# A change to a kernel

A Trainium2 kernel in raw Bass. Each change is traced through the code before it is run; then its result is given, and at the end why.

## The inputs

From the reference program:

~~~python
D_MODEL = 1024
BATCH = 1
SEQ = 256
DEPTH = 1
DEC_BATCH = 8
DEC_SEQ = 4
PAST_LEN = 2048
PAGE_SIZE = 128
D_MIX = D_MODEL
D_ATTN = D_MIX // 2
D_SSM = D_MIX - D_ATTN
HEAD_DIM = 64
N_HEADS = D_ATTN // HEAD_DIM
N_KV_HEADS = 2
GQA_GROUP = N_HEADS // N_KV_HEADS
WINDOW = 128
SSM_GROUP = 16
N_SSM_GROUPS = D_SSM // SSM_GROUP
SSM_STATE = 64
N_EXPERTS = 32
TOP_K = 4
D_FF = D_MODEL
SWIGLU_LIMIT = 7.0
SWIGLU_ALPHA = 1.702
MOE_BLOCK = 128
RMS_EPS = 1e-6
NEG_INF = -1e30
D_KV = N_KV_HEADS * HEAD_DIM
D_IN_PROJ = D_ATTN + 2 * D_KV + D_SSM
kernel_name = 'hymba_swa_sink_s5_moe_step'
~~~

The reference program's inputs, by name, type and shape:

~~~text
x_prompt: float32 [1, 256, 1024]
x_sample: float32 [8, 4, 1024]
cache_k: float32 [1, 8, 128, 2, 64]
cache_v: float32 [1, 8, 128, 2, 64]
state_ssm_re: float32 [1, 8, 32, 64]
state_ssm_im: float32 [1, 8, 32, 64]
norm_mix_g: float32 [1, 1024]
w_in: float32 [1, 1024, 1280]
q_norm_g: float32 [1, 64]
k_norm_g: float32 [1, 64]
attn_sinks: float32 [1, 8]
ssm_lambda_re: float32 [1, 32, 64]
ssm_lambda_im: float32 [1, 32, 64]
ssm_b_re: float32 [1, 32, 64, 16]
ssm_b_im: float32 [1, 32, 64, 16]
ssm_c_re: float32 [1, 32, 16, 64]
ssm_c_im: float32 [1, 32, 16, 64]
ssm_d: float32 [1, 32, 16]
ssm_log_dt: float32 [1, 32]
w_glu: float32 [1, 512, 1024]
b_glu: float32 [1, 1024]
attn_out_norm_g: float32 [1, 512]
ssm_out_norm_g: float32 [1, 512]
w_out: float32 [1, 1024, 1024]
norm_ffn_g: float32 [1, 1024]
w_router: float32 [1, 1024, 32]
b_router: float32 [1, 32]
w_gate_up: float32 [1, 32, 1024, 2048]
b_gate_up: float32 [1, 32, 2048]
w_down: float32 [1, 32, 1024, 1024]
b_down: float32 [1, 32, 1024]
~~~

## The kernel

This version passes the check below. Parts that the changes do not touch are left out, as marked.

~~~python
import numpy as np
import concourse.bass as bass
from concourse import mybir
F32 = mybir.dt.float32
I32 = mybir.dt.int32
U32 = mybir.dt.uint32
ALU = mybir.AluOpType
ACT = mybir.ActivationFunctionType
AX = mybir.AxisListType
P = 128
D = 1024
KT = D // P
NP, NB, NS = 256, 8, 4
NSAMP = NB * NS
T = NP + NSAMP
WIN = 128
DS = 512
CT = DS // P
HD = 64
NG, SG, SS = 32, 16, 64
ST = NG * SS // P
NE, TOPK = 32, 4
SLOTS = 64
HALF = D // 2
MT = 96
# ... lines 26 to 32 left out
FEW = 32
# ... lines 34 to 36 left out
KINDS = ["mid"] * 2 + list(BODY) * ROUNDS + list(LATE) * LATER + ["few"] * 2
# ... lines 38 to 47 left out
SAMPLE_KEYS = NB * WIN + NSAMP
L = 4
NC = T // L
PC = NP // L
# ... lines 52 to 60 left out
def build(nc, a):
# ... lines 62 to 64 left out
    def sb(name, shape, at, dt=F32):
# ... lines 66 to 69 left out
    GU, DN = 0, 65536
# ... lines 71 to 74 left out
    s_p0 = sb("s_p0", [8, P], GU)
    s_p1 = sb("s_p1", [8, 2 * P], GU + 4096)
    pT = sb("pT", [42 * P], GU + 16384)
    sq_a = sb("sq_a", [CT, T], GU)
    r_scan = sb("r_scan", [ST, 2, NC], GU + 40960)
# ... lines 80 to 82 left out
    kT = sb("kT", [T], GU + 58368)
    vT = sb("vT", [T], GU + 59520)
    v_tok = sb("v_tok", [3, P], GU + 60672)
    q_s = sb("q_s", [CT * NSAMP], GU + 62208)
# ... lines 87 to 90 left out
    W1c = sb("W1c", [L, 2, CT, SS], DN + 20480)
    Tz = sb("Tz", [ST, P], DN + 20480)
    G_rot = sb("G_rot", [8, 2, NC], DN + 28672)
    a_h0 = sb("a_h0", [ST, 2, NB], DN + 33280)
# ... lines 95 to 98 left out
    cacheK = sb("cacheK", [NB, WIN], DN + 53248)
    cacheV = sb("cacheV", [NB, P], DN + 57344)
# ... lines 101 to 105 left out
    s_s = sb("s_s", [2, SAMPLE_KEYS], o); o += 9216
    W16 = o; o += 16384
    Hin = r_scan
    w_out = sb("w_out", [CT, D], W16)
    QQ = o
    qT = sb("qT", [CT, T], o); o += 4608
# ... lines 112 to 119 left out
    WK = o
    p1 = sb("p1", [2, T], o); p2 = sb("p2", [2, T], o + 2304)
# ... lines 122 to 126 left out
    c1 = sb("c1", [8, 2, PC], WK)
    c2 = sb("c2", [8, 2, PC], WK + 4096)
    v16 = [sb(f"v16_{k}", [ST, 2, SG], WK + 2048 + 4096 * k) for k in range(2)]
    w_rot = sb("w_rot", [8, 2, NC], WK + 8192)
# ... lines 131 to 134 left out
    ident = sb("ident", [P], o); o += 512
# ... lines 136 to 143 left out
    mask_p = sb("mask_p", [2 * P], o)
    mask_s = sb("mask_s", [SAMPLE_KEYS], o + 1024); o += 6144
    cols = sb("cols", [N_COLS], o); o += 352
    h0 = sb("h0", [ST, 2, NB], o); o += 1024
    h_last = sb("h_last", [ST, 2, NB + 1], o); o += 1152
    st_mx = sb("st_mx", [24], o); st_neg = sb("st_neg", [18], o + 96)
# ... lines 150 to 223 left out
    banks = nc.alloc_psum_tensor("banks", [P, 8 * 512], F32)
    pb = [banks[:, 512 * k:512 * k + 512] for k in range(8)]
# ... lines 226 to 228 left out
    def S(name):
        if name not in sems:
            sems[name] = nc.alloc_semaphore(name)
        return sems[name]
# ... lines 233 to 263 left out
        eng.wait_ge(S(who + "_order"), order[who])
    def col(k, n=P):
        return cols[0:n, k:k + 1]
# ... lines 267 to 274 stand in the diff
    for kind, _, _ in TURNS:
        PT_AT.append(at)
        at += 1 if kind == "n" else 4
    assert at == 42
# ... lines 279 to 351 left out
    def y_piece(copy, j, t, *how):
        rows = slice(32 * t, 32 * t + 32)
        copy(yT[32 * j:32 * j + 32, :, t:T:L], pb[j][rows, 0:CT * NC].rearrange("p (q c) -> p q c", q=CT), *how).then_inc(
# ... lines 355 to 366 left out
    VALUES_AT = (4, 7, 5)
    @block.sync
    def _(sp):
# ... lines 370 to 401 left out
        sp.dma_start(a["new_k"][:], kT[:, P:T]).then_inc(S("out_done"), 16)
        sp.dma_start(a["new_v"][:], vT[:, P:T]).then_inc(S("out_done"), 16)
        sp.wait_ge(S("cache_in"), 32)
        sp.dma_start(a["roll_k"][:], cacheK[:, :, NS:WIN]).then_inc(S("out_done"), 16)
        sp.dma_start(a["roll_v"][:], cacheV[NS:WIN]).then_inc(S("out_done"), 16)
# ... lines 407 to 411 left out
        sp.wait_ge(S("x_ready"), 2)
# ... lines 413 to 416 left out
        sp.wait_ge(S("hlast_ready"), 2)
        sp.dma_start(a["h_last"][:], h_last[:]).then_inc(S("out_done"), 16)
# ... lines 419 to 451 left out
    def _(pe):
        def mm(out, lhsT, rhs, start, stop, **kw):
            return nc.tensor.matmul(out, lhsT, rhs, start=start, stop=stop, **kw)
        def row_sums():
            pe.wait_ge(S("ones_in"), 16)
            for k in range(KT):
                q = k % 4
                pe.wait_ge(S("xsq_ready"), k + 1)
                last = mm(pb[4][NE * q:NE * q + NE, 0:T], ones[:, 0:NE], xsq[:, k], k < 4, k >= 4,
                          tile_position=(0, NE * q))
# ... lines 462 to 481 left out
        def head_sums(i):
# ... lines 483 to 485 left out
            if i >= 2:
                pe.wait_ge(S("vs_ready"), i - 1)
            mm(pb[SUM_BANK[i]][:, 0:T], block_ones[:], qsq[:], True, True).then_inc(S("qk_sum"), 1)
        pe.wait_ge(S("const_in"), 96)
        for i in range(6):
            pe.wait_ge(wq_in[i // 2], 16)
            if i >= 2:
                pe.wait_ge(S("proj_free"), i - 1)
            for k in range(KT):
                last = mm(pb[5 + i % 2][:, 0:T], w_in[:, 4 + i, k], xg[:, k], k == 0, k == KT - 1)
                if i and k == 3:
                    head_sums(i - 1)
            last.then_inc(S("proj_done"), 1)
# ... lines 499 to 515 stand in the diff
                t = 8 * half + n
                q, j = t // 4, t % 4
                for x in range(2):
                    f = 256 * n + NC * x
# ... lines 520 to 526 stand in the diff
                for x in range(2):
                    for j in range(4):
                        last = mm(pb[7][32 * j:32 * j + 32, q * P:(q + 1) * P], bT[:, x, q, 32 * j:32 * j + 32],
                                  V[:, 4 * q + j, x, 0:L, :].rearrange("p d c -> p (d c)"), x == 0, x == 1,
                                  tile_position=(0, 32 * j))
            last.then_inc(S("k_ready"), 1)
        def outputs(j):
            for q in range(CT):
                t = 4 * q + j
                out = pb[j][:, q * NC:(q + 1) * NC]
                mm(out, Tz[:, t], U4[:, j, q], True, False)
                for x in range(2):
                    last = mm(out, V[:, t, x, 1:L + 1, :].rearrange("p d c -> p (d c)"), Hin[:, t, x], False, x == 1)
            last.then_inc(S("y_done"), 1)
        def busy(bank, src, n):
# ... lines 542 to 576 stand in the diff
            for i in range(1 if kind == "n" else 4):
                if kind == "p0":
                    src = s_p0[:, 4 * kv + i]
                elif kind == "p1":
                    src = s_p1[:, 4 * kv + i, part * P:(part + 1) * P]
                elif kind == "s":
                    src = s_s[:, kv, (4 * part + i) * WIN:(4 * part + i + 1) * WIN]
                else:
                    src = s_s[:, kv, NB * WIN:]
                m = src.shape[1]
                last = pe.transpose(bank[0:m, i * P:(i + 1) * P], src, ident[:])
            last.then_inc(S("pt_turned"), 1)
        def values(n):
            bank = pb[VALUES_AT[n]]
# ... lines 591 to 613 stand in the diff
            pe.wait_ge(S("un_ready"), CT)
            src = b_gu[:].rearrange("p (g b k) -> p b g k", b=2, k=2)
            dst = pb[0].rearrange("p (g i k) -> p i g k", i=2, k=2)
            for i in range(2):
                for b in range(2):
                    last = mm(dst[HD * b:HD * b + HD, i], ident[:, i:P:2], src[:, b], True, True,
                              tile_position=(0, HD * b))
# ... lines 621 to 644 stand in the diff
            if m >= 4:
                pe.wait_ge(S("xmid_ready"), m - 3)
            for k in range(CT):
                last = mm(pb[4 + m % 4][:, 0:T], w_out[:, k, m * P:(m + 1) * P], aT[:, k], k == 0, k == CT - 1)
            last.then_inc(S("outA_done"), 1)
        pe.wait_ge(S("wout_in"), 16)
        pe.wait_ge(S("tz_ready"), 16 * 16)
# ... lines 652 to 658 stand in the diff
        outputs(0)
        pe.wait_ge(S("asq_ready"), 4)
        mm(pb[3][:, 0:T], ones[:], sq_a[:, 0], True, True).then_inc(S("asum_ready"), 1)
        outputs(1)
# ... lines 663 to 669 stand in the diff
            m = n // 2 + CT * (n % 2)
            if n >= 4:
                pe.wait_ge(S("ga_ready" if n % 2 == 0 else "th_glu"), n // 2 - 1)
# ... lines 673 to 683 left out
        for i in range(2):
            for q in range(4):
                last = mm(pb[6][NE * q:NE * q + NE, i * P:(i + 1) * P],
                          b_dn[:].rearrange("p (e k) -> p k e", k=KT)[:, 2 * q + i], ident[:], True, True,
                          tile_position=(0, NE * q))
        last.then_inc(S("bias_turned"), 1)
        def router_part(h):
            def square(q):
                pe.wait_ge(S("x2sq_ready"), 4 * h + q + 1)
                return mm(pb[4][NE * q:NE * q + NE, 0:T], ones[:, 0:NE], x2sq[:, q], h == 0, h == 1,
                          tile_position=(0, NE * q))
# ... lines 695 to 727 left out
        for u in range(6):
            t, half = u // 2, u % 2
# ... lines 730 to 755 left out
        def first_gather():
            pe.wait_ge(S("oh_ready"), 1)
            for part in range(2):
# ... lines 759 to 765 left out
                last.then_inc(S("first_half" if part == 0 else "gathered"), 1)
# ... lines 767 to 841 left out
        def combine_last():
# ... lines 843 to 845 left out
            for c, banks_at, added in LAST_PARTS:
                for h in range(2):
                    q = 2 * h + c // 2
                    rows = slice(FEW * q, FEW * q + FEW)
                    last = mm(pair[banks_at][:, 512 * h:512 * h + T], ye_s[rows, (c % 2) * P:(c % 2 + 1) * P], gT_s[rows],
                              not added, True, tile_position=(FEW * q, 0))
                last.then_inc(S("comb_done"), 1)
        def down(w, s, kind, after, s_after, j, fill):
            def wide_part(c):
# ... lines 855 to 858 left out
                for kk in range(2):
                    f = 2 * c + kk
                    for h in range(2):
                        last = mm(pb[4][SLOTS * h:SLOTS * h + SLOTS, :], hT[:, f % 4, f // 4],
                                  dn_ring[2 * j + f // 4][:, f % 4, h * HALF:(h + 1) * HALF], f == 0, f == KT - 1,
                                  tile_position=(0, SLOTS * h))
                return last
            def slim_part(c):
# ... lines 867 to 874 left out
                for kk in range(2):
                    f = 2 * c + kk
                    for q in range(4):
                        last = mm(pb[7][FEW * q:FEW * q + FEW, 0:2 * P], hT_s[:, f % 4, f // 4],
                                  dn_ring[2 * j + f // 4][:, f % 4, q * 2 * P:(q + 1) * 2 * P], f == 0, f == KT - 1,
                                  tile_position=(0, FEW * q))
# ... lines 881 to 902 left out
        def combine(p, w, s, kind, halves=(0, 1)):
# ... lines 904 to 909 left out
            for half in halves:
                if half and kind != "mid":
                    pe.wait_ge(S("acc_done"), p * 4 + 2)
                if kind != "few":
                    for n in range(2):
# ... lines 915 to 917 left out
                        for h in range(2):
                            rows = slice(SLOTS * h, SLOTS * h + SLOTS)
# ... lines 920 to 922 left out
                if kind != "mid":
                    for n in range(2):
                        for q in (n, n + 2):
                            rows = slice(FEW * q, FEW * q + FEW)
# ... lines 927 to 929 left out
        def gate_bias(halves):
            pe.wait_ge(S("gT_ready"), 1)
            pe.wait_ge(S("bias_ready"), 2)
            for i in halves:
                for n in range(2):
                    if i:
                        pe.wait_ge(S("acc_done"), n + 1)
                    for h in range(2):
                        q = 2 * h + n
                        rows = slice(NE * q, NE * q + NE)
                        last = mm(pb[(2, 6)[n] + h][:, 0:T], bdnT[rows, i * P:(i + 1) * P], gT[rows], True, True,
                                  tile_position=(NE * q, 0))
# ... lines 942 to 1018 left out
    def _(act):
        A = nc.scalar.activation
# ... lines 1021 to 1030 left out
        for k in range(4, KT):
            A(xg[:, k], xT[:, k], ACT.Copy, scale=col(C_GMIX + k)).then_inc(S("xg_half"), 1)
# ... lines 1033 to 1049 left out
        A(sumT[:], pb[4][:, 0:T], ACT.Copy).then_inc(S("r2sum_ready"), 1)
# ... lines 1051 to 1053 left out
        A(V[:, :, 0, 0], cT[:, 0], ACT.Copy).then_inc(S("v_zero_ready"), 1)
        A(V[:, :, 1, 0], cT[:, 1], ACT.Copy, scale=-1.0).then_inc(S("v_zero_ready"), 1)
        for x, sign in ((0, 1.0), (1, -1.0)):
            for rows, c in HALVES:
                A(v16[0][rows, :, x], cT[rows, x, :, c], ACT.Copy, scale=sign).then_inc(S("v_zero_ready"), 1)
        rsqrt(r_mix[:], ms[:], r_mix[:], [("ms_ready", 1)], "r_mix_ready")
        def place_power(d):
            act.wait_ge(S("v_power"), d + 1)
            for rows, c in HALVES:
                A(V[rows, :, :, d + 1, c], v16[(d + 1) % 2][rows], ACT.Copy).then_inc(S("v_zero_ready"), 1)
        def scan_factors():
# ... lines 1065 to 1069 left out
            last.then_inc(S("r_scan_ready"), 1)
        scan_factors()
        def place_inputs(j):
            act.wait_ge(S("un_ready"), CT)
            rows = slice(32 * j, 32 * j + 32)
            for tau in range(L):
                A(U4[32 * tau:32 * tau + 32, j], uN[rows, :, tau], ACT.Copy).then_inc(S("u_ready"), 1)
        for i in range(5):
            act.wait_ge(S("proj_done"), i + 1)
            bank = pb[5 + i % 2][:, 0:T]
            if i:
                act.wait_ge(S("qk_sum"), i)
            A(qsq[:], bank, ACT.Square).then_inc(S("sq_ready"), 1)
            A(qT[:, i] if i < 4 else kT[:], bank, ACT.Copy, scale=col(C_GQ if i < 4 else C_GK)).then_inc(
                S("proj_free"), 1)
# ... lines 1085 to 1088 left out
        for heads in (slice(0, CT), slice(CT, CT + 1)):
            rsqrt(vv[:, heads], vv[:, heads], vv[:, heads], [("vs_ready", heads.stop)], "rq_ready")
        place_power(3)
        def place_b(x):
            act.wait_ge(S("bt_turned"), x + 1)
            if x == 0:
# ... lines 1095 to 1101 stand in the diff
        act.wait_ge(S("qk_ready"), 1)
# ... lines 1103 to 1109 stand in the diff
                pieces = [(s_p0[:, i], i) for i in range(8)]
            elif n == 1:
                pieces = [(s_p1[:, i], 8 + i) for i in range(8)]
            else:
                pieces = [(s_s[:, n - 2], 14 + n)]
            act.wait_ge(S("neg_ready"), 1 if n < 2 else 2)
            for k, (ap, i) in enumerate(pieces):
                last = A(ap, ap, ACT.Exp, bias=st_neg[:, i:i + 1], accum_out=st_sum[:, i:i + 1])
            last.then_inc(S("exp_done"), 1)
        def weights(n):
            if n == 0:
                pieces = [(s_p0[:, i], i) for i in range(8)]
            elif n == 1:
                pieces = [(s_p1[:, i], 8 + i) for i in range(8)]
            else:
                pieces = [(s_s[:, n - 2], 14 + n)]
            act.wait_ge(S("sum_inv"), min(n, 2) + 1)
            for ap, i in pieces:
                last = A(ap, ap, ACT.Copy, scale=st_sum[:, i:i + 1])
            last.then_inc(S("p_ready"), 1)
        def sink_part(cols_of):
            A(st_snk[:, cols_of], st_snk[:, cols_of], ACT.Exp).then_inc(S("exp_done"), 1)
        def place_weights(n):
            act.wait_ge(S("pt_turned"), n + 1)
            kind = TURNS[n][0]
            rows, width = (NSAMP, P) if kind == "n" else (P, 512)
            A(pT[0:rows, PT_AT[n] * P:PT_AT[n] * P + width], pb[5 + n % 2][0:rows, 0:width], ACT.Copy).then_inc(
                S("pt_ready"), 1)
        softmax_part(0)
        sink_part(slice(0, 8))
        softmax_part(1)
# ... lines 1141 to 1155 stand in the diff
        for n in range(3):
            act.wait_ge(S("pv_ready"), n + 1)
            w = P if n < 2 else NSAMP
            rows = pb[VALUES_AT[n]][:, 0:4 * w].rearrange("p (i q) -> p i q", i=4)
            if n < 2:
                A(sq_a[:, :, n * P:n * P + w], rows, ACT.Square).then_inc(S("asq_ready"), 1)
            for i in range(CT):
                last = A(aT[:, i, n * P:n * P + w], rows[:, i], ACT.Copy, scale=col(C_GATT + i))
            last.then_inc(S("a_part_ready"), 1)
            if n == 2:
                A(sq_a[:, :, n * P:n * P + w], rows, ACT.Square).then_inc(S("asq_ready"), 1)
        for j in range(4):
            act.wait_ge(S("y_done"), j + 1)
            for t in range(2):
                y_piece(A, j, t, ACT.Copy)
# ... lines 1171 to 1198 left out
        A(sumT[:], pb[4][:, 0:T], ACT.Copy).then_inc(S("r2sum_ready"), 1)
        rsqrt(rt[0:MT], rt[0:MT], rt[0:MT], [("x2v_ready", 2)], "rt_ready")
        act.wait_ge(S("bias_turned"), 2)
        A(bdnT[:], pb[6][:, 0:2 * P], ACT.Copy).then_inc(S("bias_ready"), 1)
        XB = (0, 1, 2, 3, 6, 7)
        act.wait_ge(S("outB_done"), KT)
        for u in range(6):
# ... lines 1206 to 1208 left out
            half = x_tok[u // 2][0:MT, (u % 2) * HALF:(u % 2 + 1) * HALF]
# ... lines 1210 to 1215 left out
        def act_gathered(g):
            act.wait_ge(S("gathered"), g + 1)
            A(gath[:], pb[5][:], ACT.Copy).then_inc(S("gath_ready"), 1)
        def act_turned(g):
            act.wait_ge(S("xe_turned"), g + 1)
            A(xe[:].rearrange("p c h s -> p (c h s)"), pb[6][:], ACT.Copy).then_inc(S("xe_ready"), 1)
        def act_gates(b):
            act.wait_ge(S("g_turned"), b + 1)
            A(gT[:], pb[7][:, 0:T], ACT.Copy).then_inc(S("gT_ready"), 1)
        def act_gate(e):
            act.wait_ge(S("g_acc"), e + 1)
            A(blocks_out(raw[:, 0]), blocks_in(pb[0]), ACT.Copy).then_inc(S("g_copied"), 1)
# ... lines 1228 to 1230 left out
        def act_result(p):
            act.wait_ge(S("dn_used"), p * 4 + 4)
            A(ye[:], pb[4][:], ACT.Copy, scale=0.5).then_inc(S("ye_ready"), 1)
        def act_gathered_s(g):
            act.wait_ge(S("gather_s"), g * 2 + 1)
            A(gath_s[:], pb[7][:, 0:2 * P], ACT.Copy).then_inc(S("copied_s"), 1)
        def act_turned_s(g):
            act.wait_ge(S("gather_s"), g * 2 + 2)
            A(xe_s[:].rearrange("p c q s -> p (c q s)"), pb[7][:, 2 * P:4 * P], ACT.Copy).then_inc(S("copied_s"), 1)
        def act_gates_s(s):
            act.wait_ge(S("g_turned_s"), s + 1)
            A(gT_s[:], pb[6][:, 0:T], ACT.Copy).then_inc(S("gT_s_ready"), 1)
        def act_raw_s(p):
            act.wait_ge(S("gu_used"), p * 8 + 8)
            A(blocks_out(raw_s[:]), blocks_in(pb[5]), ACT.Copy).then_inc(S("raw_s_ready"), 1)
# ... lines 1246 to 1248 left out
        def act_result_s(p):
            act.wait_ge(S("dn_used"), p * 4 + 4)
            A(ye_s[:], pb[7][:, 0:2 * P], ACT.Copy, scale=0.5).then_inc(S("ye_s_ready"), 1)
# ... lines 1252 to 1319 left out
    def _(dve):
        X = nc.vector
        def link(ins):
            ordered(dve, "dve", ins)
# ... lines 1324 to 1338 left out
        link(X.scalar_tensor_tensor(out=ta, in0=tb, scalar=-TWO_PI_HI, in1=ta, op0=ALU.mult, op1=ALU.add))
        link(X.scalar_tensor_tensor(out=ta, in0=tb, scalar=-TWO_PI_LO, in1=ta, op0=ALU.mult, op1=ALU.add))
# ... lines 1341 to 1351 left out
        X.scalar_tensor_tensor(out=ta, in0=are, scalar=-1.0, in1=l_re, op0=ALU.add, op1=ALU.mult)
        X.scalar_tensor_tensor(out=ang, in0=are, scalar=-1.0, in1=l_im, op0=ALU.add, op1=ALU.mult)
# ... lines 1354 to 1370 left out
        def row_product(src, re, im, d):
# ... lines 1372 to 1374 left out
            X.tensor_tensor(W1c[:, d, 1], W1c[:, d, 1], bb_tmp[:, 0], ALU.add).then_inc(S("w1c_ready"), 1)
# ... lines 1376 to 1383 left out
        for c in range(CT):
            X.tensor_tensor(uN[:, c].rearrange("p l c -> p c l"), pb[c][:, 0:T].rearrange("p (c l) -> p c l", l=L),
                            r_mix[:].rearrange("p (c l) -> p c l", l=L), ALU.mult).then_inc(S("un_ready"), 1)
        def power(d):
            if d == 0:
                dve.wait_ge(S("v_zero_ready"), 6)
            else:
                dve.wait_ge(S("v_power"), d)
            if d >= 2:
                dve.wait_ge(S("v_zero_ready"), 6 + 2 * (d - 1))
# ... lines 1394 to 1400 left out
            X.tensor_tensor(dst[:, :, 1], o1[:, :, 1], o2[:, :, 0], ALU.subtract).then_inc(S("v_power"), 1)
# ... lines 1402 to 1430 left out
        def angle_table(half, steps=range(6)):
            tiles = slice(8 * half, 8 * half + 8)
            if half == 0 and steps[0] == 0:
                dve.wait_ge(S("u_ready"), 16)
            def grid8(ap):
                return ap.rearrange("p t (a b) -> p t a b", a=8)
            def slow(x):
                return wide(f_tab[:, x, tiles], 3, 8)
            def fast(x):
                return wide(e_tab[:, x, tiles, 0:8], 2, 8)
            o1, o2 = [grid8(c[:].rearrange("p t x c -> p (t x c)")[:, 0:8 * PC].rearrange("p (t c) -> p t c", t=8))
                      for c in (c1, c2)]
            for step in steps:
                if step == 0:
                    X.tensor_tensor(grid8(E[:, 0, tiles]), slow(0), fast(0), ALU.mult)
                elif step == 1:
                    X.tensor_tensor(o1, slow(1), fast(1), ALU.mult)
                elif step == 2:
                    X.tensor_tensor(grid8(E[:, 1, tiles]), slow(1), fast(0), ALU.mult)
                elif step == 3:
                    link(X.tensor_tensor(o2, slow(0), fast(1), ALU.mult))
                elif step == 4:
# ... lines 1453 to 1490 stand in the diff
        def weight_sums(done, part):
            dve.wait_ge(S("exp_done"), done)
# ... lines 1493 to 1520 stand in the diff
            link(X.tensor_tensor(st_snk[:, 8:16], sink8, st_neg[:, 8:16], ALU.subtract))
# ... lines 1522 to 1528 stand in the diff
            X.tensor_scalar(st_neg[:, 16:18], st_neg[:, 16:18], -1.0, None, ALU.mult).then_inc(S("neg_ready"), 1)
        def norm_finish(bank, dst, n, eps, ready, signal):
            dve.wait_ge(S(ready), 1)
            X.tensor_scalar(dst, pb[bank][:, 0:T], 1 / n, eps, ALU.mult, ALU.add).then_inc(S(signal), 1)
# ... lines 1533 to 1540 left out
        def xmid(m):
            dve.wait_ge(S("outA_done"), m + 1)
            if m:
                dve.wait_ge(S("xmid_ready"), m)
            link(X.tensor_tensor(v_rot[:, 1], pb[4 + m % 4][:, 0:T], v_rot[:, 0], ALU.mult))
            X.tensor_tensor(xT[:, m], xT[:, m], v_rot[:, 1], ALU.add).then_inc(S("xmid_ready"), 1)
        def head_mean(i):
            dve.wait_ge(S("qk_sum"), i + 1)
            X.scalar_tensor_tensor(out=vv[:, i], in0=pb[(7, 4, 7, 4, 7)[i]][:, 0:T], scalar=1 / HD, in1=ms[:],
                                   op0=ALU.mult, op1=ALU.add).then_inc(S("vs_ready"), 1)
# ... lines 1551 to 1566 left out
        powers(f_tab, 1, 1, 1)
        head_mean(3)
# ... lines 1569 to 1600 stand in the diff
        link(X.tensor_tensor(sq_a[:, 2], sq_a[:, 2], sq_a[:, 3], ALU.add))
        X.tensor_tensor(sq_a[:, 0], sq_a[:, 0], sq_a[:, 2], ALU.add).then_inc(S("asq_ready"), 1)
        for j in range(4):
            dve.wait_ge(S("y_done"), j + 1)
            for t in range(2, 4):
# ... lines 1606 to 1618 stand in the diff
            dve.wait_ge(S("th_glu"), c + 1)
            X.scalar_tensor_tensor(out=uT[:, c], in0=v_glu(1, c), scalar=1.0, in1=v_glu(0, c), op0=ALU.add,
# ... lines 1621 to 1624 left out
        X.tensor_reduce(fold[:], ident[:].rearrange("p (j c) -> p c j", j=4), AX.X, ALU.add)
# ... lines 1626 to 1632 left out
        for kind in ("many", "mid", "few"):
            at = [p for p in range(2, NE) if KINDS[p] == kind]
            while at:
# ... lines 1636 to 1638 left out
                at, r = at[n:], r + n
# ... lines 1640 to 1667 left out
        X.tensor_tensor(ex4[M], v8[M, :, 0:TOPK], wide(v8[M, :, 0], 2, TOPK), ALU.subtract).then_inc(S("top_ready"), 1)
# ... lines 1669 to 1679 left out
        link(X.scalar_tensor_tensor(out=Q, in0=pb[4][M, 0:3 * NE].rearrange("p (t e) -> p t e", t=3), scalar=1.0,
                                    in1=sel[M], op0=ALU.add, op1=ALU.mult))
# ... lines 1682 to 1704 left out
        def hidden(p, w, s, x):
            at = (w + s) * 4
            dve.wait_ge(S("gu_used"), p * 8 + 8)
            X.tensor_copy(blocks_out(raw[:, 1]), blocks_in(pb[1])).then_inc(S("l_copied"), 1)
            for part, dst in enumerate((hg, hl)):
                bias = b_gu[:, bass.ds(x * 16 + 8 * part, 8)].rearrange("p (h c) -> p c h", h=2)
                dve.wait_ge(S("h_turned"), w * 2 + (part + 1))
                X.tensor_tensor(dst[:], pb[2 + part].rearrange("p (c h s) -> p c h s", c=4, h=2), wide(bias, 3, SLOTS),
                                ALU.add).then_inc(S("h_step"), 1)
            dve.wait_ge(S("h_step"), at + 1)
# ... lines 1715 to 1725 left out
        def hidden_s(s, passes, x):
            at = passes * 4
# ... lines 1728 to 1759 left out
        link(X.scalar_tensor_tensor(out=key[:], in0=cnt[:], scalar=float(SLOTS), in1=ids, op0=ALU.mult, op1=ALU.subtract))
# ... lines 1761 to 1849 left out
        link(item_slots(dve.snap(y_reg, min_val=0, max_val=NE - 1), 0))
# ... lines 1851 to 1918 left out
    heads = np.concatenate([(4 * (p // HD) + i) * HD + p % HD for i in range(4)])
    tokens = np.concatenate([x["x_prompt"].reshape(NP, D), x["x_sample"].reshape(NSAMP, D)])
    w_in = x["w_in"][0]
    att, kv = DS, 2 * HD
# ... lines 1923 to 1929 left out
        rows = np.repeat(v.reshape(CT, 8, SS), SG, axis=1)
# ... lines 1931 to 1989 left out
~~~

## The check

Each version is built for the chip and then run in the instruction-level simulator with its race detector on. The run must end, and the outputs must be finite and agree with the reference within bounds. A version can fail by a data race, a semaphore race, a deadlock, NaN or inf, wrong values, a read of memory that it has not written, or a refusal by the build. The simulator fills memory that was never written with NaN and refuses most reads of bytes that still belong to an earlier tile.

## Change 1, to the kernel above

~~~diff
--- before.py
+++ after.py
@@ -267,8 +267,8 @@
     def wide(ap, axis, n):
         shape = list(ap.shape)
         return ap.unsqueeze(axis).to_broadcast(shape[:axis] + [n] + shape[axis:])
-    SCORES = [("p0", 0, 0), ("p0", 1, 0), ("p1", 0, 0), ("p1", 0, 1), ("p1", 1, 0), ("p1", 1, 1),
-              ("s", 0, 0), ("s", 0, 1), ("n", 0, 0), ("s", 1, 0), ("s", 1, 1), ("n", 1, 0)]
+    SCORES = [("p0", 0), ("p1", 0), ("p1", 1), ("s", 0), ("s", 1), ("n", 0)]
+    SCORE_BANKS = ((4, 7), (5, 6))
     TURNS = [("p0", 0, 0), ("p0", 1, 0), ("p1", 0, 0), ("p1", 0, 1), ("p1", 1, 0), ("p1", 1, 1),
              ("s", 0, 0), ("s", 0, 1), ("n", 0, 0), ("s", 1, 0), ("s", 1, 1), ("n", 1, 0)]
     PT_AT, at = [], 0
@@ -499,17 +499,17 @@
         def turn_b(x):
             if x == 0:
                 pe.wait_ge(S("w1c_ready"), 1)
-                pe.wait_ge(S("vs_ready"), 4)
-            else:
-                pe.wait_ge(S("bt_ready"), 2)
+                pe.wait_ge(S("un_ready"), CT)
             for q in range(CT):
-                last = pe.transpose(pb[4][0:SS, q * P:(q + 1) * P], W1c[:, 0, x, q], ident[:])
+                last = pe.transpose(pb[1 + x][0:SS, q * P:(q + 1) * P], W1c[:, 0, x, q], ident[:])
             last.then_inc(S("bt_turned"), 1)
         def inputs(half):
             if half == 0:
                 pe.wait_ge(S("w1_in"), 16 * 8 * L)
                 pe.wait_ge(S("u_ready"), 16)
                 pe.wait_ge(S("bias_ready"), 1)
+                pe.wait_ge(S("v_tok_ready"), 3)
+                pe.wait_ge(S("bt_ready"), 4)
             else:
                 pe.wait_ge(S("x_free"), 1)
             for n in range(8):
@@ -520,7 +520,7 @@
                     last = mm(four[:, f:f + NC], W1[:, j, x, q], U4[:, j, q], True, True)
             last.then_inc(S("x_ready"), 1)
         def kernels():
-            pe.wait_ge(S("v_tok_ready"), 3)
+            pe.wait_ge(S("score_used"), 6)
             pe.wait_ge(S("v_zero_ready"), 6 + 2 * (L - 1))
             pe.wait_ge(S("bt_ready"), 4)
             for q in range(CT):
@@ -542,35 +542,41 @@
             for _ in range(n):
                 mm(pb[bank][:, 0:src.shape[1]], ident[:], src, True, True)
         def score(n):
-            kind, kv, part = SCORES[n]
-            bank = pb[5 + n % 2]
+            kind, part = SCORES[n]
             if n >= 2:
                 pe.wait_ge(S("score_used"), n - 1)
             elif n == 0:
-                pe.wait_ge(S("proj_free"), 5)
+                pe.wait_ge(S("vs_ready"), 5)
                 pe.wait_ge(S("qk_ready"), 2)
             else:
+                pe.wait_ge(S("proj_free"), 5)
                 pe.wait_ge(S("v_ready"), 1)
-            rows = slice(HD * kv, HD * kv + HD)
+            if kind == "s":
+                pe.wait_ge(S("qs_ready"), 1)
+                pe.wait_ge(S("cache_in"), 32)
+            def heads(width, lhsT, rhs):
+                for kv in range(2):
+                    rows = slice(HD * kv, HD * kv + HD)
+                    last = mm(pb[SCORE_BANKS[n % 2][kv]][:, width], lhsT(rows), rhs(rows), True, True,
+                              tile_position=(HD * kv, 0))
+                return last
             if kind == "p0":
                 for i in range(4):
-                    last = mm(bank[:, i * P:(i + 1) * P], qT[rows, i, 0:P], kT[rows, 0:P], True, True)
+                    last = heads(slice(i * P, (i + 1) * P), lambda r: qT[r, i, 0:P], lambda r: kT[r, 0:P])
             elif kind == "p1":
                 for i in range(2):
-                    last = mm(bank[:, i * 2 * P:(i + 1) * 2 * P], qT[rows, 2 * part + i, P:2 * P], kT[rows, 0:2 * P],
-                              True, True)
+                    last = heads(slice(i * 2 * P, (i + 1) * 2 * P), lambda r: qT[r, 2 * part + i, P:2 * P],
+                                 lambda r: kT[r, 0:2 * P])
             elif kind == "s":
-                pe.wait_ge(S("qs_ready"), 1)
-                pe.wait_ge(S("cache_in"), 32)
-                last = mm(bank[:], q_s[rows], cacheK[rows, 4 * part:4 * part + 4, :], True, True)
+                last = heads(slice(0, 512), lambda r: q_s[r], lambda r: cacheK[r, 4 * part:4 * part + 4, :])
             else:
-                last = mm(bank[:, 0:NSAMP], q_s[rows], kT[rows, NP:T], True, True)
+                last = heads(slice(0, NSAMP), lambda r: q_s[r], lambda r: kT[r, NP:T])
             last.then_inc(S("score_ready"), 1)
         def turn(n):
             kind, kv, part = TURNS[n]
             bank = pb[5 + n % 2]
             if n < 2:
-                pe.wait_ge(S("score_used"), 12)
+                pe.wait_ge(S("score_used"), 6)
             else:
                 pe.wait_ge(S("pt_ready"), n - 1)
             pe.wait_ge(S("p_ready"), {"p0": 1, "p1": 2, "s": 3 + kv, "n": 3 + kv}[kind])
@@ -591,23 +597,23 @@
             pe.wait_ge(S("pt_ready"), (2, 6, 12)[n])
             if n == 1:
                 pe.wait_ge(S("kd_ready"), 1)
-            for kv in range(2):
-                out = bank[HD * kv:HD * kv + HD, :]
-                d = slice(HD * kv, HD * kv + HD)
-                at = [PT_AT[k] * P for k, u in enumerate(TURNS) if u[1] == kv]
-                if n == 0:
-                    last = mm(out, v_tok[:, 0, d], pT[:, at[0]:at[0] + 512], True, True, tile_position=(0, HD * kv))
-                elif n == 1:
-                    for b in range(2):
-                        last = mm(out, v_tok[:, b, d], pT[:, at[1 + b]:at[1 + b] + 512], b == 0, b == 1,
-                                  tile_position=(0, HD * kv))
-                else:
-                    pe.wait_ge(S("cache_in"), 32)
-                    for b in range(NB):
-                        f = at[3 + b // 4] + (b % 4) * P
-                        mm(out[:, 0:P], cacheV[:, b, d], pT[:, f:f + P], b == 0, False, tile_position=(0, HD * kv))
-                    last = mm(out[:, 0:P], v_tok[0:NSAMP, 2, d], pT[0:NSAMP, at[5]:at[5] + P], False, True,
-                              tile_position=(0, HD * kv))
+            at = [[PT_AT[k] * P for k, u in enumerate(TURNS) if u[1] == kv] for kv in range(2)]
+            def heads(columns, lhsT, rhs, start, stop):
+                for kv in range(2):
+                    last = mm(bank[HD * kv:HD * kv + HD, 0:columns], lhsT(slice(HD * kv, HD * kv + HD)), rhs(at[kv]), start,
+                              stop, tile_position=(0, HD * kv))
+                return last
+            if n == 0:
+                last = heads(512, lambda d: v_tok[:, 0, d], lambda f: pT[:, f[0]:f[0] + 512], True, True)
+            elif n == 1:
+                for b in range(2):
+                    last = heads(512, lambda d: v_tok[:, b, d], lambda f: pT[:, f[1 + b]:f[1 + b] + 512], b == 0, b == 1)
+            else:
+                pe.wait_ge(S("cache_in"), 32)
+                for b in range(NB):
+                    heads(P, lambda d: cacheV[:, b, d],
+                          lambda f: pT[:, f[3 + b // 4] + (b % 4) * P:f[3 + b // 4] + (b % 4 + 1) * P], b == 0, False)
+                last = heads(P, lambda d: v_tok[0:NSAMP, 2, d], lambda f: pT[0:NSAMP, f[5]:f[5] + P], False, True)
             last.then_inc(S("pv_ready"), 1)
         def turn_gate_bias():
             pe.wait_ge(S("late_in"), 48)
@@ -621,24 +627,25 @@
             last.then_inc(S("bias_turned"), 1)
         turn_b(0)
         turn_gate_bias()
-        for n in range(6):
+        for n in range(2):
             score(n)
-        pe.wait_ge(S("vs_ready"), 5)
         for t, (f, n) in enumerate(TT):
-            pe.transpose(pb[7][0:n, t * P:(t + 1) * P], vT[:, f:f + n], ident[:]).then_inc(S("v_turned"), 1)
+            pe.transpose(pb[3][0:n, t * P:(t + 1) * P], vT[:, f:f + n], ident[:]).then_inc(S("v_turned"), 1)
         turn_b(1)
-        for n in range(6, 12):
+        for n in range(2, 4):
             score(n)
         inputs(0)
+        for n in range(4, 6):
+            score(n)
+        inputs(1)
         kernels()
-        for n in range(2):
-            turn(n)
-        inputs(1)
-        for n in range(2, 6):
+        for n in range(6):
             turn(n)
         values(0)
+        for n in range(6, 9):
+            turn(n)
         values(1)
-        for n in range(6, 12):
+        for n in range(9, 12):
             turn(n)
         values(2)
         def out_a(m):
@@ -652,7 +659,8 @@
         pe.wait_ge(S("a_part_ready"), 3)
         out_a(0)
         pe.wait_ge(S("asq_ready"), 3)
-        out_a(1)
+        for m in range(1, 4):
+            out_a(m)
         pe.wait_ge(S("x_free"), 2)
         pe.wait_ge(S("v_zero_ready"), 6 + 2 * L)
         pe.wait_ge(S("hin_ready"), 2)
@@ -663,7 +671,7 @@
         outputs(2)
         pe.wait_ge(S("av_ready"), 1)
         outputs(3)
-        for m in range(2, KT):
+        for m in range(4, KT):
             out_a(m)
         pe.wait_ge(S("wglu_in"), 16)
         for n in range(2 * CT):
@@ -1095,7 +1103,7 @@
                 act.wait_ge(S("cleared"), 3)
             for h in range(2):
                 A(bT[SS * h:SS * h + SS, x].rearrange("p q (j h c) -> p h (q j) c", h=2, c=SG)[:, h],
-                  pb[4][0:SS].rearrange("p (j h c) -> p h j c", h=2, c=SG)[:, h], ACT.Copy).then_inc(S("bt_ready"), 1)
+                  pb[1 + x][0:SS].rearrange("p (j h c) -> p h j c", h=2, c=SG)[:, h], ACT.Copy).then_inc(S("bt_ready"), 1)
         place_b(0)
         act.wait_ge(S("bias_turned"), 1)
         A(b_gu[:], pb[0][:], ACT.Copy).then_inc(S("bias_ready"), 1)
@@ -1103,7 +1111,7 @@
         A(q_s[:].rearrange("p (i q) -> p i q", i=CT), qT[:, :, NP:T], ACT.Copy).then_inc(S("qs_ready"), 1)
         act.wait_ge(S("v_turned"), 3)
         for t, (f, n) in enumerate(TT):
-            A(v_tok[0:n, t], pb[7][0:n, t * P:(t + 1) * P], ACT.Copy).then_inc(S("v_tok_ready"), 1)
+            A(v_tok[0:n, t], pb[3][0:n, t * P:(t + 1) * P], ACT.Copy).then_inc(S("v_tok_ready"), 1)
         place_b(1)
         def softmax_part(n):
             if n == 0:
@@ -1141,15 +1149,15 @@
         sink_part(slice(8, 16))
         weights(0)
         weights(1)
+        for n in range(6):
+            place_weights(n)
         softmax_part(2)
         softmax_part(3)
         sink_part(slice(16, 18))
+        weights(2)
+        weights(3)
         act.wait_ge(S("k_ready"), 1)
         A(taps[:].rearrange("p q c -> p (q c)"), pb[7], ACT.Copy).then_inc(S("kd_ready"), 1)
-        for n in range(6):
-            place_weights(n)
-        weights(2)
-        weights(3)
         for n in range(6, 12):
             place_weights(n)
         act.wait_ge(S("tz_ready"), 16 * 16)
@@ -1453,38 +1461,41 @@
                     X.tensor_tensor(grid8(E[:, 0, tiles]), grid8(E[:, 0, tiles]), o1, ALU.subtract)
                 else:
                     link(X.tensor_tensor(grid8(E[:, 1, tiles]), grid8(E[:, 1, tiles]), o2, ALU.add))
-        def recur(half):
+        def recur(half, steps):
             tiles = slice(8 * half, 8 * half + 8)
             x = four.rearrange("p (t f) -> p t f", t=8)[:, :, 0:2 * NC].rearrange("p t (x c) -> p t x c", x=2)
             cos, sin = wide(E[:, 0, tiles], 2, 2), wide(E[:, 1, tiles], 2, 2)
-            dve.wait_ge(S("x_ready"), half + 1)
-            if half:
-                dve.wait_ge(S("hlast_ready"), 1)
-            else:
-                dve.wait_ge(S("v_zero_ready"), 6 + 2 * L)
-            X.tensor_tensor(c1[:], x[:, :, :, 0:PC], cos, ALU.mult)
-            X.tensor_tensor(c2[:], x[:, :, :, 0:PC], sin, ALU.mult)
-            X.tensor_tensor(w_rot[:, :, :, PC:NC], x[:, :, :, PC:NC], a_h0[:, tiles], ALU.add).then_inc(S("x_free"), 1)
-            dve.wait_ge(S("x_free"), half + 1)
-            X.tensor_tensor(w_rot[:, :, 0, 0:PC], c1[:, :, 0], c2[:, :, 1], ALU.add)
-            link(X.tensor_tensor(w_rot[:, :, 1, 0:PC], c1[:, :, 1], c2[:, :, 0], ALU.subtract))
-            if half == 0:
-                dve.wait_ge(S("r_scan_ready"), 1)
-            link(X.tensor_tensor_scan(G_rot[:].rearrange("p t x c -> p (t x c)"),
-                                      r_scan[:, tiles].rearrange("p t x c -> p (t x c)"),
-                                      w_rot[:].rearrange("p t x c -> p (t x c)"), 0.0, ALU.mult, ALU.add))
-            if half == 0:
-                weight_sums(7, slice(16, 18))
-            g = G_rot[:, :, :, 0:PC]
-            X.tensor_tensor(c1[:], g, cos, ALU.mult)
-            link(X.tensor_tensor(c2[:], g, sin, ALU.mult))
-            m, e = PC - 1, slice(PC - 1, PC)
-            X.tensor_copy(Hin[:, tiles, :, PC:NC], h0[:, tiles])
-            X.tensor_tensor(Hin[:, tiles, 0, 1:PC], c1[:, :, 0, 0:m], c2[:, :, 1, 0:m], ALU.subtract)
-            X.tensor_tensor(Hin[:, tiles, 1, 1:PC], c1[:, :, 1, 0:m], c2[:, :, 0, 0:m], ALU.add).then_inc(S("hin_ready"), 1)
-            X.tensor_tensor(h_last[:, tiles, 0, 0:1], c1[:, :, 0, e], c2[:, :, 1, e], ALU.subtract)
-            X.tensor_tensor(h_last[:, tiles, 1, 0:1], c1[:, :, 1, e], c2[:, :, 0, e], ALU.add)
-            X.tensor_copy(h_last[:, tiles, :, 1:NB + 1], G_rot[:, :, :, PC:NC]).then_inc(S("hlast_ready"), 1)
+            if "turn" in steps:
+                dve.wait_ge(S("x_ready"), half + 1)
+                if half:
+                    dve.wait_ge(S("hlast_ready"), 1)
+                X.tensor_tensor(c1[:], x[:, :, :, 0:PC], cos, ALU.mult)
+                X.tensor_tensor(c2[:], x[:, :, :, 0:PC], sin, ALU.mult)
+                X.tensor_tensor(w_rot[:, :, :, PC:NC], x[:, :, :, PC:NC], a_h0[:, tiles], ALU.add).then_inc(
+                    S("x_free"), 1)
+            if "scan" in steps:
+                dve.wait_ge(S("x_free"), half + 1)
+                X.tensor_tensor(w_rot[:, :, 0, 0:PC], c1[:, :, 0], c2[:, :, 1], ALU.add)
+                link(X.tensor_tensor(w_rot[:, :, 1, 0:PC], c1[:, :, 1], c2[:, :, 0], ALU.subtract))
+                if half == 0:
+                    dve.wait_ge(S("r_scan_ready"), 1)
+                link(X.tensor_tensor_scan(G_rot[:].rearrange("p t x c -> p (t x c)"),
+                                          r_scan[:, tiles].rearrange("p t x c -> p (t x c)"),
+                                          w_rot[:].rearrange("p t x c -> p (t x c)"), 0.0, ALU.mult, ALU.add))
+            if "back" in steps:
+                g = G_rot[:, :, :, 0:PC]
+                if half == 0:
+                    dve.wait_ge(S("v_zero_ready"), 6 + 2 * L)
+                X.tensor_tensor(c1[:], g, cos, ALU.mult)
+                link(X.tensor_tensor(c2[:], g, sin, ALU.mult))
+                m, e = PC - 1, slice(PC - 1, PC)
+                X.tensor_copy(Hin[:, tiles, :, PC:NC], h0[:, tiles])
+                X.tensor_tensor(Hin[:, tiles, 0, 1:PC], c1[:, :, 0, 0:m], c2[:, :, 1, 0:m], ALU.subtract)
+                X.tensor_tensor(Hin[:, tiles, 1, 1:PC], c1[:, :, 1, 0:m], c2[:, :, 0, 0:m], ALU.add).then_inc(
+                    S("hin_ready"), 1)
+                X.tensor_tensor(h_last[:, tiles, 0, 0:1], c1[:, :, 0, e], c2[:, :, 1, e], ALU.subtract)
+                X.tensor_tensor(h_last[:, tiles, 1, 0:1], c1[:, :, 1, e], c2[:, :, 0, e], ALU.add)
+                X.tensor_copy(h_last[:, tiles, :, 1:NB + 1], G_rot[:, :, :, PC:NC]).then_inc(S("hlast_ready"), 1)
         def skip_selector():
             link(X.tensor_reduce(c_sel[:], ident[:].rearrange("p (j c) -> p c j", j=4), AX.X, ALU.add))
             link(X.tensor_tensor(d_sel[:], wide(cols[:, C_D:C_D + CT], 2, 32), wide(c_sel[:], 1, CT), ALU.mult))
@@ -1493,28 +1504,30 @@
             link(X.tensor_tensor(st_sum[:, part], st_sum[:, part], st_snk[:, part], ALU.add))
             X.reciprocal(st_sum[:, part], st_sum[:, part]).then_inc(S("sum_inv"), 1)
         def masked_scores(n):
-            kind, kv, part = SCORES[n]
-            bank = pb[5 + n % 2]
+            kind, part = SCORES[n]
             dve.wait_ge(S("score_ready"), n + 1)
             if n == 0:
                 dve.wait_ge(S("mask_in"), 32)
             sc = HD ** -0.5
-            if kind == "p0":
-                ops = [(s_p0[:, 4 * kv + i], bank[:, i * P:(i + 1) * P], mask_p[:, P:2 * P], 4 * kv + i) for i in range(4)]
-            elif kind == "p1":
-                ops = [(s_p1[:, 4 * kv + 2 * part + i], bank[:, i * 2 * P:(i + 1) * 2 * P], mask_p[:],
-                        8 + 4 * kv + 2 * part + i) for i in range(2)]
-            elif kind == "s":
-                f = part * 512
-                ops = [(s_s[:, kv, f:f + 512], bank[:], mask_s[:, f:f + 512], 16 + 3 * kv + part)]
-            else:
-                ops = [(s_s[:, kv, NB * WIN:], bank[:, 0:NSAMP], mask_s[:, NB * WIN:], 18 + 3 * kv)]
-            for out, ps, mask, k in ops:
-                last = X.tensor_tensor_reduce(out, ps, mask, sc, -3e38, ALU.add, ALU.max, st_mx[:, k:k + 1])
+            for kv in range(2):
+                bank = pb[SCORE_BANKS[n % 2][kv]]
+                if kind == "p0":
+                    ops = [(s_p0[:, 4 * kv + i], bank[:, i * P:(i + 1) * P], mask_p[:, P:2 * P], 4 * kv + i)
+                           for i in range(4)]
+                elif kind == "p1":
+                    ops = [(s_p1[:, 4 * kv + 2 * part + i], bank[:, i * 2 * P:(i + 1) * 2 * P], mask_p[:],
+                            8 + 4 * kv + 2 * part + i) for i in range(2)]
+                elif kind == "s":
+                    f = part * 512
+                    ops = [(s_s[:, kv, f:f + 512], bank[:], mask_s[:, f:f + 512], 16 + 3 * kv + part)]
+                else:
+                    ops = [(s_s[:, kv, NB * WIN:], bank[:, 0:NSAMP], mask_s[:, NB * WIN:], 18 + 3 * kv)]
+                for out, ps, mask, k in ops:
+                    last = X.tensor_tensor_reduce(out, ps, mask, sc, -3e38, ALU.add, ALU.max, st_mx[:, k:k + 1])
             last.then_inc(S("score_used"), 1)
         def maxima_prompt():
             sink8 = cols[:, C_SINK:C_SINK + 8]
-            dve.wait_ge(S("score_used"), 6)
+            dve.wait_ge(S("score_used"), 3)
             X.tensor_tensor(st_neg[:, 0:8], st_mx[:, 0:8], sink8, ALU.max)
             link(X.tensor_tensor(st_neg[:, 8:16], st_mx[:, 8:16], sink8, ALU.max))
             X.tensor_tensor(st_snk[:, 0:8], sink8, st_neg[:, 0:8], ALU.subtract)
@@ -1522,7 +1535,7 @@
             X.tensor_scalar(st_neg[:, 0:16], st_neg[:, 0:16], -1.0, None, ALU.mult).then_inc(S("neg_ready"), 1)
         def maxima_sample():
             sink2 = cols[:, C_SINK + 8:C_SINK + 10]
-            dve.wait_ge(S("score_used"), 12)
+            dve.wait_ge(S("score_used"), 6)
             link(X.tensor_reduce(st_mx[:, 22:24], st_mx[:, 16:22].rearrange("p (k j) -> p k j", k=2), AX.X, ALU.max))
             link(X.tensor_tensor(st_neg[:, 16:18], st_mx[:, 22:24], sink2, ALU.max))
             link(X.tensor_tensor(st_snk[:, 16:18], sink2, st_neg[:, 16:18], ALU.subtract))
@@ -1569,32 +1582,32 @@
         powers(f_tab, 1, 2, 2)
         powers(f_tab, 1, 4, 3)
         sample_start()
+        angle_table(0, range(0, 3))
         head_mean(4)
         dve.wait_ge(S("rq_ready"), 1)
         X.tensor_tensor(qT[:], qT[:], vv[:, 0:CT], ALU.mult).then_inc(S("qk_ready"), 1)
+        angle_table(0, range(3, 4))
         dve.wait_ge(S("rq_ready"), 2)
         X.tensor_tensor(kT[:], kT[:], vv[:, CT], ALU.mult).then_inc(S("qk_ready"), 1)
         dve.wait_ge(S("proj_done"), 6)
         X.tensor_tensor(vT[:], pb[6][:, 0:T], r_mix[:], ALU.mult).then_inc(S("v_ready"), 1)
-        for n in range(6):
+        for n in range(3):
             masked_scores(n)
-            if n == 1:
-                angle_table(0, range(0, 1))
         maxima_prompt()
-        angle_table(0, range(1, 3))
-        for n in range(6, 9):
-            masked_scores(n)
-        angle_table(0, range(3, 5))
-        for n in range(9, 12):
+        masked_scores(3)
+        angle_table(0, range(4, 6))
+        recur(0, ("turn",))
+        weight_sums(2, slice(0, 8))
+        for n in range(4, 6):
             masked_scores(n)
         maxima_sample()
-        angle_table(0, range(5, 6))
-        weight_sums(2, slice(0, 8))
-        angle_table(1, range(0, 3))
         weight_sums(4, slice(8, 16))
-        angle_table(1, range(3, 6))
-        recur(0)
-        recur(1)
+        recur(0, ("scan",))
+        weight_sums(7, slice(16, 18))
+        recur(0, ("back",))
+        dve.wait_ge(S("hlast_ready"), 1)
+        angle_table(1)
+        recur(1, ("turn", "scan", "back"))
         dve.wait_ge(S("hlast_ready"), 2)
         dve.wait_ge(S("asq_ready"), 3)
         X.tensor_tensor(sq_a[:, 0], sq_a[:, 0], sq_a[:, 1], ALU.add)
@@ -1606,13 +1619,15 @@
                 y_piece(X.tensor_copy, j, t)
             if j == 0:
                 norm_finish(3, v_rot[:, 0], DS, EPS, "asum_ready", "av_ready")
-        dve.wait_ge(S("ar_ready"), 1)
-        xmid(0)
+            else:
+                dve.wait_ge(S("ar_ready"), 1)
+                xmid(j - 1)
+        xmid(3)
         for c in range(CT):
             gelu_poly(c)
         for c in range(CT):
             gelu_end(c)
-        for m in range(1, KT):
+        for m in range(4, KT):
             xmid(m)
         for c in range(CT):
             dve.wait_ge(S("ga_ready"), c + 1)
~~~

### Trace

1. The hunks, in order.
- SCORES falls from 12 entries to 6 (kind, part), with SCORE_BANKS ((4,7),(5,6)).
- `turn_b` moves from `pb[4]` to `pb[1 + x]` and waits on un_ready. `inputs(0)` gains v_tok_ready 3 and bt_ready 4.
- `kernels` swaps v_tok_ready for score_used 6.
- `score` does both kv heads per step with a row `tile_position`. `turn` waits score_used 6.
- `values` interleaves kv.
- PE order changes; the V transposes go to `pb[3]`; `inputs(1)` comes before `kernels`; `out_a(1..3)` come early.
- ACT: `place_b` and v_tok read the new banks; `place_weights(0..5)`, `weights(2..3)` and the taps copy are reordered.
- DVE: `recur` is split into turn/scan/back with the v_zero_ready wait moved; `masked_scores` covers both heads; `maxima_*` thresholds become 3 and 6; the main order and `xmid` change.

2. New banks of the small transposes. `turn_b(0)` waits `un_ready` CT = 4, the four reads of `pb[0..3]`, so banks 1, 2 and 3 are free. The gate-bias matmuls use bank 0 under the same wait. ACT reads bank 1 after bt_turned 1, bank 3 after v_turned 3, bank 2 after bt_turned 2. All are different banks from those being written. `vT` is written before v_ready, which `score(1)` waits for ahead of the transposes. `four` holds 8 × 256 = 2048 columns, four banks; its definition is left out, but everything in banks 0 to 3 is covered by bias_ready 1, v_tok_ready 3 and bt_ready 4. Closed.

3. Score banks. Score 0 writes 4 and 7, last used by `head_sums` (7,4,7,4,7); `vs_ready` 5 means all five were read. Score 1 writes 5 and 6: proj_free 5 covers projections 0 to 4, v_ready covers projection 5 in `pb[6]`. Score 2 waits score_used 1, score 5 waits 4; each is the previous user of its pair. Could two row tiles meet in one bank? kv 0 always takes bank 4 or 5, kv 1 bank 7 or 6, so different row tiles never share a bank, which is the hazard the Trainium skill's PSUM page names. K = 64 at rows 0 or 64, with M = 128, matches the start partition. The lambdas are called at once, so `i` and `b` are current.

4. `values` interleaved. kv 0 writes partitions 0 to 63, kv 1 64 to 127 of one bank. The Trainium skill (PSUM) says the clearing of written-bits is per bank and 32-partition quadrant, so the open groups are independent. `at[kv]` has six entries; f[3], f[4] and f[5] are the s, s, n turns. At b = 7, f[4] + 3·128. Correct.

5. Does the earlier angle table hang? Step 0 waits `u_ready` 16 before `head_mean(4)`, while ACT's second rsqrt waits vs_ready 5. The calls of `place_inputs` are not printed. After its definition, the only unprinted ACT lines before that rsqrt are 1085 to 1088, and the code from the rsqrt to `place_b(1)` is shown without a call, while `inputs(0)` needs u_ready 16 and is needed by later ACT work. So they stand ahead of the vs_ready 5 wait. The ACT loop at i = 4 needs proj_done 5 and qk_sum 4, which need vs_ready no higher than 3; `head_mean(3)` is already done. No cycle.

6. Does step 0 read finished f_tab data? Bodies of `powers` and `sample_start` are left out. Consecutive `powers(f_tab, 1, 2, 2)` and `powers(f_tab, 1, 4, 3)` have the same read-after-write with nothing between, so the ordering must be inside them. Residual doubt on the temporaries of `sample_start`. Steps 1 and 3 write only the first 2048 bytes of c1 and c2 (8·64·4): WK to +2048 and +4096 to +6144, clear of v16 at +2048 and +6144. The link in step 3 covers steps 0 to 2; step 4 reads after it.

7. The moved `v_zero_ready` wait. `turn` writes all of c1 (4096 bytes, over v16_0) and c2 (over v16_1) without waiting for 6 + 2L = 14. Can `place_power(3)` still be reading v16_0? `turn` waits x_ready 1; `inputs(0)` waits bt_ready 4; that is `place_b(1)` on ACT, issued after `place_power(3)`. The Trainium skill calls the ScalarE queue strict FIFO, and this kernel signals several activations with one increment on the last one (exp_done), so bt_ready 4 stands behind those reads. Closed by `pe.wait_ge(S("bt_ready"), 4)`.

8. The rest of `recur`. `scan` waits x_free 1, which follows c1, c2 and w_rot. `back` follows the linked scan; Hin overlays r_scan tiles already read. `angle_table(1)` writes c1 only after hlast_ready 1. `recur(1)` turn follows the linked step 5. `inputs(1)` waits x_free 1, so PSUM is free.

9. Circular waits across PE, ACT and DVE. DVE: masks 0 to 2, maxima, mask 3, turn (x_ready 1, PE after score 3), sums for exp_done 2, masks 4 and 5, maxima, sums for exp_done 4. Score 4 needs score_used 3, score 5 needs 4, both earlier on DVE. PE then does `inputs(1)`, `kernels` (score_used 6, bank 7 free), turns 0 to 5 with p_ready 2. ACT: weights(1), placements 0 to 5, softmax 2 and 3, `weights(2)` on sum_inv 3. DVE gives it after scan and exp_done 7, with no wait on PE's later work. Turn 8 needs pt_ready 7, placement 6, which follows taps; k_ready came earlier. `values(1)` needs kd_ready in bank 7, then turn 9 needs pt_ready 8. No cycle. `values(0)` takes bank 4 and `values(2)` bank 5 after pt_ready 12.

10. DMA on x_ready 2. The `x_ready` 2 that it waits for now precedes `kernels`. Its lines are left out. Its target and that area's previous holder are not printed. Kernels read bT and V, and V is read again by `outputs`. No printed conflict.

11. The output tail. `out_a(1)` takes bank 5 after asq_ready 3, the last read of `values(2)`; bank 6 was released by pt_ready 12, bank 7 by a_part_ready. `out_a(4)` waits xmid_ready 1. On DVE, `xmid(0)` at j = 1 waits ar_ready; its ACT line is left out, but av_ready comes at j = 0 and PE outputs 1 to 3 need no later DVE step, so ACT can pass its y loop. Each xmid runs once: 0 to 3, then 4 to 7. Counters keep one producer.

12. Forecast: no printed fault. The riskiest new access is the unguarded `c1[:]` write over v16, closed by bt_ready 4 in `inputs(0)`. The doubts are unprinted aliases of the buffers written earlier. A pass is the likelier result.

Verdict before the run: it passes the check (chance of passing: 77 in 100).

### Result

The version passed the check. It also gave the right result on a Trainium2 chip.

## Why change 1 passed

A near version failed with a data race:

~~~text
PsumBankConflict: PSUM bank conflict (core 0): PE WRITE(banks) and the earlier Activation READ(banks) both use PSUM bank 5, partitions 0-31, and nothing orders them: the earlier instruction is Activation instruction #160 and engine PE is only synchronized with Activation instructions through #159.
Prior Instruction I-3504 : ACT Activation out=[dt.float32@sq_a_61_set+256:[[1152, 128], [288, 4], [1, 32]]] in=[dt.float32@banks_set+2560:[[4096, 128], [1, 128]], 0, 1, 0] func=ActivationFunctionType.Square  update:S[asq_ready]++1
[cut]
~~~

From that version to this one:

~~~diff
--- before.py
+++ after.py
@@ -658,7 +658,8 @@
         pe.wait_ge(S("tz_ready"), 16 * 16)
         pe.wait_ge(S("a_part_ready"), 3)
-        for m in range(4):
+        out_a(0)
+        pe.wait_ge(S("asq_ready"), 3)
+        for m in range(1, 4):
             out_a(m)
-        pe.wait_ge(S("asq_ready"), 3)
         pe.wait_ge(S("x_free"), 2)
         pe.wait_ge(S("v_zero_ready"), 6 + 2 * L)
~~~

The change moves `out_a(2)` and `out_a(3)` ahead of `outputs(0)`, beside `out_a(1)`. The tightest spot is bank 5: `VALUES_AT = (4, 7, 5)` puts `values(2)` there, and `out_a(1)` writes `pb[4 + m % 4]`, also bank 5.

ACT reads bank 5 in two steps after `pv_ready` 3. First come the copies that end with `a_part_ready` 3. Then, only for `n == 2`, comes the Square that raises `asq_ready`. So `pe.wait_ge(S("a_part_ready"), 3)` does not cover that Square; `pe.wait_ge(S("asq_ready"), 3)` does. Here it stands after `out_a(0)` (bank 4, read out by then) and before `out_a(1)`.

The near version runs all four `out_a` first and waits `asq_ready` 3 afterwards. Its message names that pair: a PE write against Activation #160, a Square of `banks_set+2560` (5 × 512) into `sq_a` at 256 (2 × 128), with PE synchronized only through #159. The kernel before the change also waited before `out_a(1)`.

The rule, from the message and the skill's PSUM page: two engines on one bank and quadrant need an ordering, and an increment covers only reads issued up to it.

Most of the other new PSUM and scratch uses close on printed waits, such as bt_ready 4 before the c1 write.

The trace in hindsight. Step 11 decided it: it names asq_ready 3 as the last read of `values(2)` before `out_a(1)` takes bank 5, which is the near version's fault. Step 7 rightly closes c1 over v16 by bt_ready 4.

False in step 11: "Counters keep one producer". `asq_ready` has two: three ACT Squares and one DVE add. They stay ordered because DVE waits for 3 first. False in step 1: "`out_a(1..3)` come early"; `out_a(1)` already stood there, and only 2 and 3 moved.

Steps 5, 6, 10 and 11 (the ar_ready line) rested partly on left-out lines. The pass settles those doubts for the checker; the chip run gave the right result.

To carry over. When matmuls into a reused PSUM bank move earlier, find the last ACT or DVE read of that bank and check that the wait counts an increment at or after that read, since an earlier increment of the same loop may leave a later read uncovered.
